# A change to a kernel

A Trainium2 kernel in Tile. Each change is traced through the code before it is run; then its result is given, and at the end why.

## The inputs

From the reference program:

~~~python
D_MODEL = 1024
BATCH = 1
SEQ = 1024
DEPTH = 2
DEC_BATCH = 8
DEC_SEQ = 8
PAST_LEN = 2048
PAGE_SIZE = 128
N_A_LAYERS = DEPTH // 2
D_MIX = D_MODEL
D_MEM = D_MODEL // 4
D_MAIN = D_MIX - D_MEM
MEM_HEADS = 4
MEM_HEAD_DIM = D_MEM // MEM_HEADS
MEM_TOKENS = 256
S5_GROUP_CH = 16
S5_GROUPS = D_MAIN // S5_GROUP_CH
S5_STATE = 64
S5_CHUNK = 128
FOX_HEAD_DIM = 64
FOX_HEADS = D_MAIN // FOX_HEAD_DIM
Q_BLOCK = 128
D_FF = 4 * D_MODEL
RMS_EPS = 1e-6
NEG_INF = -1e30
kernel_name = "yoco_s5_fox_hybrid_step"
~~~

## The kernel

This version passes the check below. Parts that the changes do not touch are left out, as marked.

~~~python
import math
from contextlib import ExitStack, nullcontext
import concourse.bass as bass
import concourse.tile as tile
from concourse import mybir
from concourse._compat import with_exitstack
F32 = mybir.dt.float32
F32R = mybir.dt.float32r
I32 = mybir.dt.int32
AF = mybir.ActivationFunctionType
ALU = mybir.AluOpType
AX = mybir.AxisListType
PSUM = bass.MemoryType.PSUM
# ... lines 14 to 16 left out
NC = len(CH)
CN = 272
# ... lines 19 to 38 left out
def yoco_step(ctx: ExitStack, tc: tile.TileContext, I, O, upto=99, dbg=None):
    nc = tc.nc
    V, S, G, PE, SY = nc.vector, nc.scalar, nc.gpsimd, nc.tensor, nc.sync
# ... lines 42 to 54 left out
    class Place:
        def __init__(self, area, lo, hi):
            self.t, self.o, self.hi = area, lo, hi
        def words(self, n):
            self.o += n
            assert self.o <= self.hi, (self.o, self.hi)
            return Place(self.t, self.o - n, self.o)
        def sub(self, o, n):
            assert self.o + o + n <= self.hi
            return Place(self.t, self.o + o, self.o + o + n)
        def at(self, shape, dt=F32):
            n = math.prod(shape[1:])
            assert self.o + n <= self.hi, (shape, self.o, self.hi)
            return shaped(self.t.tile[0:shape[0], self.o:self.o + n], shape, dt)
        def __call__(self, shape, dt=F32):
            return self.words(math.prod(shape[1:])).at(shape, dt)
        def ring(self, n, size):
            return Ring([self.words(size) for _ in range(n)])
    class Ring:
        def __init__(self, places):
            self.p, self.i = places, 0
        def __call__(self, shape, dt=F32):
            self.i += 1
            return self.p[(self.i - 1) % len(self.p)].at(shape, dt)
# ... lines 79 to 113 left out
        SY.dma_start(out=t, in_=I[name])
# ... lines 115 to 123 left out
    sq0 = flex.words(3 * 768)
    sq = Ring([sq0.sub(768 * i, 768) for i in range(3)])
    rs0 = flex.words(3 * 384)
    rsr = Ring([rs0.sub(384 * i, 384) for i in range(3)])
    nt0 = flex.words(4 * 432)
    nt = Ring([nt0.sub(432 * i, 432) for i in range(4)])
# ... lines 130 to 151 left out
    def mm(out, a, b, first, last):
        PE.matmul(out, a, b, start=first, stop=last)
# ... lines 154 to 204 left out
        V.tensor_tensor(t, rs, rs, op=ALU.mult)
        V.scalar_tensor_tensor(t, ps[:, :w], EPS, t, op0=ALU.add, op1=ALU.mult)
        V.tensor_scalar(t, t, -0.5, 1.5, op0=ALU.mult, op1=ALU.add)
        V.tensor_tensor(rs, rs, t, op=ALU.mult)
# ... lines 209 to 223 left out
        V.tensor_scalar(t, t, MAGIC, None, op0=ALU.subtract)
        V.scalar_tensor_tensor(x, t, -LN2_H, x, op0=ALU.mult, op1=ALU.add)
        V.scalar_tensor_tensor(x, t, -LN2_L, x, op0=ALU.mult, op1=ALU.add)
        V.tensor_scalar(ni, t, 127.0, None, op0=ALU.add)
        V.tensor_scalar(ni, ni, 23, None, op0=ALU.logical_shift_left)
# ... lines 229 to 231 left out
        V.scalar_tensor_tensor(out, out, 1.0, ni.bitcast(F32), op0=ALU.add, op1=ALU.mult)
    def after(ins):
        return tc.issue_after(ins.ins) if ins else nullcontext()
# ... lines 235 to 243 left out
    def out_proj(ys, w, hs, done, ins=None):
        Pq[:] = phase_mlp()
        more = [Pq[i].sub(WT * j, WT).at([128, 8, 128], F32R) for i in (2, 3) for j in range(2)]
# ... lines 247 to 279 left out
    def operands(b11, b12, b21, b22, extra, put, which=(0, 1, 2, 5, 6)):
# ... lines 281 to 298 left out
    def weight_ops(src, cells, sh, more=False):
# ... lines 300 to 303 left out
        SY.dma_start(out=raw, in_=src[0])
# ... lines 305 to 312 left out
        at = turn["at"]
        r = [wr[j].at([128, 2, *sh], F32R) for j in at]
# ... lines 315 to 318 left out
        if more:
            r.append(wr[turn["free"]].at([128, 2, *sh], F32R))
            put(7, a21)
        G.tensor_tensor(a22, a21, a22, op=ALU.add)
        G.tensor_tensor(a21, a11, a21, op=ALU.subtract)
        G.tensor_tensor(a11, a22, a11, op=ALU.subtract)
# ... lines 325 to 327 left out
        G.tensor_tensor(a12, a12, a11, op=ALU.subtract)
# ... lines 329 to 331 left out
    def seven(lhs, rhs, nk, gs, tmp, out):
        s1, u2, u4 = (t[:, gs] for t in tmp)
        def product(i):
            n = turn["bank"] = (turn["bank"] + 1) % 3
            v = shaped(banks[:, 1024 * n:1024 * n + 1024], [128, 2, 512], F32)[:, :, 0:CN]
            for g in range(gs.start, gs.stop):
                for k in range(nk):
                    mm3(v[:, g], *lhs(i, k), *rhs(i, g, k), k == 0, k == nk - 1)
            return v[:, gs]
        S.activation(s1, product(0), AF.Copy)
        yield
        V.tensor_tensor(u2, product(1), s1, op=ALU.add)
# ... lines 344 to 346 left out
        V.tensor_tensor(u4, product(3), u2, op=ALU.add)
# ... lines 348 to 350 left out
        V.tensor_tensor(u2, p, u2, op=ALU.add)
# ... lines 352 to 356 left out
    def by_turns(*seqs):
        for _ in zip(*seqs):
            tick()
    def mlp_norm(h, c, gi):
        w = CH[c][1]
        last = c == NC - 1
        s1 = rms_sums(h, w)
        SY.dma_start(out=hmid[c], in_=h)
        x = h
        def rest():
            rs = rms_scale(s1, w)
            if last:
# ... lines 369 to 371 left out
            else:
                V.tensor_tensor(x, h, rs[:, None, :].broadcast_to([128, 8, w]), op=ALU.mult)
# ... lines 374 to 381 left out
            if last:
# ... lines 383 to 389 left out
            elif not last:
                operands(*b, nt0.at([128, 4, w]), put, (1, 5))
                held.append(lambda: operands(*b, None, put, (6,)))
            else:
# ... lines 394 to 396 left out
                held.append(lambda: operands(*b, setA[0].at([128, 4, w]), put, (1, 6)))
        defer(2, rest)
    def mlp(l, hs, done, each=None):
        sh = [128, 2, CN]
        tmps = Ring([setA[i].sub(544 * j, 544) for i, j in
                     ((3, 0), (2, 0), (1, 1), (3, 1), (2, 1), (1, 2), (1, 3), (3, 2), (3, 3), (1, 0))])
        first = Ring([setA[i].sub(544 * j, 544) for i, j in
                      ((0, 0), (0, 1), (0, 2), (0, 3), (1, 2), (1, 3), (1, 0))])
        hl = Ring([setA[i].sub(1088 * j, 1088) for i, j in ((2, 1), (0, 0), (0, 1))])
        hl4 = [hl.p[i] for i in (0, 1, 2, 0)]
        late = []
        def up_weights(j, more=False):
# ... lines 409 to 411 left out
        hring = Ring(hplace)
        residual = setC[0]
        loads = []
        def load_on(to, src):
            with after(loads[-1]) if loads else nullcontext():
                loads.append(SY.dma_start(out=to, in_=src))
        def to_hidden(j, q):
# ... lines 419 to 423 left out
            if b < 7:
                operands(q[0][0], q[0][1], q[1][0], q[1][1], tmps(sh), put)
                return
            for (m, n), place in zip(((0, 0), (1, 1), (0, 1), (1, 0)), hl4):
# ... lines 428 to 432 left out
                if late:
                    load_operands(late.pop(0))
# ... lines 435 to 438 left out
        def next_operands(b):
            t = [hring([128, 2, 2, 2 * CN], F32R) for _ in range(7)]
# ... lines 441 to 447 left out
        for n, j in enumerate(jorder):
            take = tmps if n else first
            tmp = [take(sh) for _ in range(3)]
            q = [[take(sh) for _ in range(2)] for _ in range(2)]
            for gs in (slice(0, 1), slice(1, 2)) if n < 2 else (slice(0, 2),):
                if n == 0 and gs.start:
                    continue
                def out(m, n, ps, u):
                    x = q[m][n][:, gs]
# ... lines 457 to 459 left out
                by_turns(seven(lambda i, k: (W[i][:, 0, k, :], W[i][:, 1, k, :]),
                               lambda i, g, k: (xop(i, g)[:, 0, k, :], xop(i, g)[:, 1, k, :]), 4, gs, tmp, out))
# ... lines 462 to 476 left out
            else:
# ... lines 478 to 480 left out
                late[:] = [(4, 5, 6)]
                hl4 = [hl.p[1], hl.p[0], hl.p[2], setA[1].sub(1088, 1088)]
# ... lines 483 to 485 left out
        small = joined([sq0, rs0])
        tmps = Ring([small.sub(544 * i, 544) for i in range(6)])
        for b in range(7):
# ... lines 489 to 494 left out
            for d in range(2):
                if b + d:
                    W = down_weights(b, d)
                def down(e):
# ... lines 499 to 505 left out
                    return seven(lambda i, k: (W[i][:, 0, e, k, :], W[i][:, 1, e, k, :]),
                                 lambda i, g, k: tuple(ops[i][:, k, x, CN * g:CN * g + CN] for x in range(2)),
                                 2, slice(0, 2), [tmps(sh) for _ in range(3)], out)
# ... lines 509 to 511 left out
                for e in range(2):
                    m0 = 4 * d + 2 * e
                    by_turns(down(e))
                    if 0 < b < 5:
                        for m in range(m0, m0 + 2):
                            hc = hs[b - 1][:, m, :]
                            G.tensor_tensor(hc, hc, hr[:, m, :], op=ALU.add)
        ebank = Banks([0, 1, 2, 3, 4, 5, 6])
        hc = []
        for k in range(4):
            t = Pq[k].at([128, 2, T], F32R)
            SY.dma_start(out=t.bitcast(F32), in_=hcnv[k])
            hc.append(t)
        W = [wall(I["w_down"][l, 7, i], [128, 4, 256]) for i in range(4)]
        for c, (t0, w) in enumerate(CH):
            for m in range(8):
                H, L = W[m // 2]
                ms = slice(128 * (m % 2), 128 * (m % 2) + 128)
                ps = ebank([128, 512])
                for k in range(4):
                    x = hc[k][:, :, t0:t0 + w]
                    mm3(ps[:, :w], H[:, k, ms], L[:, k, ms], x[:, 0, :], x[:, 1, :], k == 0, k == 3)
                r = hs[c][:, m, :]
# ... lines 535 to 537 left out
            done(hs[c], c)
# ... lines 539 to 544 left out
    hscr = [dt_(f"hscr{c}", [128, 8, w]) for c, (_, w) in enumerate(CH)]
# ... lines 546 to 555 left out
    def make_ev_qmem(l, first, ring):
        def ev(i, c, ps, w):
            t = ring([128, w])
            S.activation(t, ps, AF.Copy, scale=0.125)
            SY.dma_start(out=qmscr[l][:, i - first, CH[c][0]:CH[c][0] + w], in_=t)
        return ev
    def mem_attn(l, pf, pr, mb, oring, ys_to=None, extra=None):
        kb0, qr0, qf0, pw0 = pr.words(2048), pr.words(1024), pf.words(512), pf.words(3072)
        kb = [kb0.sub(1024 * i, 1024).at([128, 2, 512], F32R) for i in range(2)]
        qr = Ring([qr0.sub(256 * i, 256) for i in range(4)])
        qfr = Ring([qf0.sub(256 * i, 256) for i in range(2)])
        prr = Ring([pw0.sub(1024 * i, 1024) for i in range(2)])
        kt, vt = (pw0.sub(2048 + 512 * i, 512).at([128, 2, 256]) for i in range(2))
        SY.dma_start(out=kt, in_=mkscr[l])
        SY.dma_start(out=vt, in_=mvscr[l])
        G.memset(kb0.at([128, 2048], F32R).bitcast(F32), 0.0)
        for e in range(2):
            es = slice(64 * e, 64 * e + 64)
            cs = slice(256 * e, 256 * e + 256)
            split(kb[0][es, :, cs], kb[1][es, :, cs], kt[es])
        if extra:
            kvr = [extra.words(512) for _ in range(8)]
            sp, qs, qb = (x.at(d) for x, d in ((pw0.sub(2048, 512), [128, 2, 2, 128]), (kvr[7], [128, 2, 64]),
                                              (pf.words(512), [128, 8, 2, 32])))
        else:
            kvr = [pw0.sub(512 * i, 512) for i in (0, 1, 2, 3, 5)]
            ys, qb = pf([128, 2, 64]), pw0.sub(2048, 512).at([128, 8, 2, 32])
            sp, qs = qf0.at([128, 2, 2, 128]), qr0.at([128, 2, 64], F32R).bitcast(F32)
        kvr = Ring(kvr)
        so = sp.rearrange("p b m k -> p (b m k)")[:, 0:256]
        def samples():
            SY.dma_start(out=qs, in_=qmscr[l][:, :, 1024:1088])
            G.memset(qb, 0.0)
            for a in range(2):
                for e in range(2):
                    es = slice(64 * e, 64 * e + 64)
                    h = 2 * a + e
                    G.tensor_copy(qb[es, :, a, 8 * h:8 * h + 8],
                                  qs[es, a, :].rearrange("p (s n) -> p n s", s=8))
# ... lines 595 to 602 left out
            for g in range(2):
                ps = mb([128, 256])
                for a in range(2):
                    for n in range(4):
                        mm(ps[32 * n:32 * n + 32, :], qb[:, 4 * g + n, a, :], kc[4 * g + n][:, a, :], a == 0, a == 1)
                load_next(4)
                st = stats([128, 12])
                V.tensor_reduce(st[:, 0:1], ps, axis=AX.X, op=ALU.max, negate=True)
# ... lines 611 to 619 left out
                for n in range(4):
                    for m in range(2):
                        mm(po[32 * n:32 * n + 32, :], sp[:, 1, m, 32 * n:32 * n + 32], vc[4 * g + n][:, m, :],
# ... lines 623 to 628 left out
                for a in range(2):
                    for e in range(2):
                        es = slice(64 * e, 64 * e + 64)
                        src = tp[es, a, :, 2 * a + e, :]
                        to = [x.rearrange("p (s n) -> p n s", s=8)[:, 4 * g:4 * g + 4, :] for x in (
                            [x[es, 6 + a, SAM] for x in ys_to] if ys_to else [ys[es, a, :]])]
# ... lines 635 to 642 left out
        for b in range(8):
            qf = qfr([128, 2, 128])
            SY.dma_start(out=qf, in_=qmscr[l][:, :, 128 * b:128 * b + 128])
            qh = [qr([128, 2, 128], F32R) for _ in range(2)]
            split(qh[0], qh[1], qf)
            o = oring([128, 2, 128])
            for a in range(2):
# ... lines 650 to 653 left out
                V.tensor_reduce(st[:, 0:2], ps, axis=AX.X, op=ALU.max, negate=True)
                pw = prr([128, 2, 4, 128])
                p = pw[:, 0].rearrange("p (e t) m -> p e (t m)", e=2)
# ... lines 657 to 662 left out
                for i in range(4):
                    PE.transpose(tp[:, i, :], pw[:, 0, i, :], ident)
                if a:
                    S.activation(pw[:, 1], tp, AF.Copy)
                else:
                    V.tensor_copy(pw[:, 1], tp)
                po = mb([128, 128])
                for m in range(2):
                    for e in range(2):
                        h = 2 * a + e
                        mm(po[64 * e:64 * e + 64, :], vt[:, m, 64 * h:64 * h + 64], pw[:, 1, 2 * e + m, :],
                           m == 0, m == 1)
                S.activation(o[:, a, :], po, AF.Copy)
                if a:
                    SY.dma_start(out=ymscr[l][:, :, 128 * b:128 * b + 128], in_=o)
                if extra and b > 1:
                    next(sm, None)
                yield
        for _ in sm:
            yield
    def load_ym(l, c, w=None):
        xH, xL = pair(c)
        t0, w = CH[c][0], w or CH[c][1]
        t = sq([128, 2, w])
        SY.dma_start(out=t, in_=ymscr[l][:, :, t0:t0 + w])
        split(xH[:, 6:8, 0:w], xL[:, 6:8, 0:w], t)
    ones_m = top([128, 128])
    V.memset(ones_m, 1.0 / 1024.0)
    epst, hpi, one1 = top([128, 1]), top([128, 1]), top([128, 1])
    V.memset(epst, EPS)
    V.memset(hpi, math.pi / 2)
# ... lines 694 to 702 stand in the diff
    prm, tg, jg = pp([128, 72]), pp([128, 9]), pp([128, 24])
    SY.dma_start(out=prm, in_=I["s5_alog"])
    gains = const("gains", [128, 6, 8])
    dmas = []
    def halves(srcs, Hs, Ls, shape=(128, 4, 256), raws=wf[2:4]):
        r = []
        for kh in range(2):
            raw, H, L = raws[kh].at(shape), Hs[kh].at(shape, F32R), Ls[kh].at(shape, F32R)
            dmas.append(SY.dma_start(out=raw, in_=srcs[kh]))
            split(H, L, raw, G if kh else V)
            r.append((H, L))
        return r
    def mem_load(Hs, Ls):
        return zip(*halves([I["memT"][:, 4 * kh:4 * kh + 4, :] for kh in range(2)], Hs, Ls))
    mH, mL = mem_load(wr[4:6], wr[6:8])
    SY.dma_start(out=tg, in_=I["tgrid"])
    SY.dma_start(out=jg, in_=I["jgrid"])
    ident = const("ident", [128, 128])
    causal = const("causal", [128, 128])
    def mem_keys(l, e):
        return [wtwo(I["w_mk"][l, m], [128, 8, 128], e) for m in range(2)]
    def mem_keys_of(l, kvring, wk):
        kt = kvring([128, 2, 256])
        for m in range(2):
# ... lines 727 to 731 left out
            S.activation(kt[:, m, :], ps[:, :256], AF.Copy)
        SY.dma_start(out=O["mkT"][l], in_=kt)
        SY.dma_start(out=mkscr[l], in_=kt)
    def mem_values_of(l, kvring, wv):
        vt = kvring([128, 2, 256])
        for mt in range(2):
            ps = dbank([128, 512])
            sl = slice(128 * mt, 128 * mt + 128)
            for k in range(8):
                a, b = k // 4, k % 4
                mm3(ps[:, :256], mH[a][:, b, sl], mL[a][:, b, sl],
                    wv[a][0][:, b, :], wv[a][1][:, b, :], k == 0, k == 7)
            S.activation(vt[:, mt, :], ps[:, :256], AF.Copy)
        SY.dma_start(out=O["mv"][l], in_=vt)
        SY.dma_start(out=mvscr[l], in_=vt)
# ... lines 747 to 752 left out
    wide = Ring([nt0.sub(768 * i, 768) for i in range(2)])
    def norm0(c):
        w = CH[c][1]
        ps = nbank([128, 512])
        for i in range(4):
            t = wide([128, 2, w])
            S.activation(t, hx[c][:, 2 * i:2 * i + 2, :], AF.Square)
            for j in range(2):
                mm(ps[:, :w], ones_m, t[:, j, :], i + j == 0, i + j == 4)
# ... lines 762 to 765 left out
    wk1 = halves([I["w_mk"][1, m] for m in range(2)],
                 *([x.sub(1024 * i, 1024) for i in range(2)] for x in rest_), [128, 8, 128], wf[0:2])
    after_x = dmas[-1]
    wv = halves([I["w_mv"][0, kh] for kh in range(2)],
                *([x.sub(3072, 1024), x.sub(4096, 1024)] for x in rest_))
    hx += [load_x(c, after_x) for c in range(1, NC)]
    kvr = Ring([u3.sub(0, 512), u3.sub(512, 512)])
    norm0(0)
    mem_keys_of(0, kvr, wk)
    wv1 = halves([I["w_mv"][1, kh] for kh in range(2)], [rest_[0].sub(2048, 1024), wr[2]],
                 [rest_[1].sub(2048, 1024), wr[3]])
# ... lines 777 to 783 left out
    def trig(e, sin_o, cos_o, grid, wh, wl, ph, t):
        e.tensor_tensor(ph, grid, wh, op=ALU.mult)
        V.tensor_scalar(t, ph, MAGIC, MAGIC, op0=ALU.add, op1=ALU.subtract)
        e.tensor_tensor(ph, ph, t, op=ALU.subtract)
        e.tensor_tensor(t, grid, wl, op=ALU.mult)
        e.tensor_tensor(ph, ph, t, op=ALU.add)
        V.tensor_scalar(t, ph, MAGIC, MAGIC, op0=ALU.add, op1=ALU.subtract)
        e.tensor_tensor(ph, ph, t, op=ALU.subtract)
        V.tensor_scalar(ph, ph, 0.49999997, -0.49999997, op0=ALU.min, op1=ALU.max)
        S.activation(sin_o, ph, AF.Sin, scale=TWO_PI)
        V.scalar_tensor_tensor(t, ph, -1.0, ph, op0=ALU.mult, op1=ALU.max)
        S.activation(cos_o, t, AF.Sin, scale=-TWO_PI, bias=hpi)
    cmask = pp([128, 16])
    SY.dma_start(out=cmask, in_=I["cmask"])
    s5d = pp([128, 6])
    SY.dma_start(out=s5d, in_=I["s5_d"])
# ... lines 800 to 802 left out
    V.tensor_tensor(x1, ar, dt, op=ALU.mult)
    V.tensor_tensor(th, ai, dt, op=ALU.mult)
    V.tensor_scalar(t1, th, 1.0 / TWO_PI, MAGIC, op0=ALU.mult, op1=ALU.add)
    V.tensor_scalar(t1, t1, MAGIC, None, op0=ALU.subtract)
# ... lines 807 to 811 left out
    V.tensor_tensor(t1, th, rhf, op=ALU.subtract)
    wh, wl = tiny(), tiny()
    V.tensor_scalar(t2, rhf, IT_L, None, op0=ALU.mult)
    V.scalar_tensor_tensor(t2, t1, 1.0 / TWO_PI, t2, op0=ALU.mult, op1=ALU.add)
    V.tensor_scalar(t1, rhf, IT_H, None, op0=ALU.mult)
    V.tensor_tensor(wh, t1, t2, op=ALU.add)
    V.tensor_scalar(wh, wh, 24.0, 24.0, op0=ALU.add, op1=ALU.subtract)
    V.tensor_tensor(wl, t1, wh, op=ALU.subtract)
    V.tensor_tensor(wl, wl, t2, op=ALU.add)
    wh8, wl8 = tiny(), tiny()
    V.tensor_scalar(t1, wh, 8.0, None, op0=ALU.mult)
    V.tensor_scalar(t2, t1, MAGIC, MAGIC, op0=ALU.add, op1=ALU.subtract)
    V.tensor_tensor(wh8, t1, t2, op=ALU.subtract)
    V.tensor_scalar(wl8, wl, 8.0, None, op0=ALU.mult)
    sh = [128, 9, 24]
    tgb = tg[:, :, None].broadcast_to(sh)
    def rowb(a):
        return a[:, None, :].broadcast_to(sh)
    are, aim, mag = pp(sh), pp(sh), pp(sh)
    tmp = early([128, 2, 9, 24])
    q1, q2 = tmp[:, 0], tmp[:, 1]
    V.tensor_tensor(q1, tgb, rowb(x1), op=ALU.mult)
    expacc(mag, q1, q2, early([128, 9, 24], I32))
# ... lines 835 to 849 stand in the diff
    trig(V, ts_, tc_, jg[:, None, :].broadcast_to(sh3), wh8[:, :, None].broadcast_to(sh3),
         wl8[:, :, None].broadcast_to(sh3), t3[:, 0], t3[:, 1])
    cr, ci, den = pp([128, 24]), pp([128, 24]), tiny()
    V.tensor_tensor(den, ar, ar, op=ALU.mult)
    V.tensor_tensor(t1, ai, ai, op=ALU.mult)
    V.tensor_tensor(den, den, t1, op=ALU.add)
    V.reciprocal(den, den)
    V.tensor_scalar(t1, are[:, 7, :], 1.0, None, op0=ALU.subtract)
    V.tensor_tensor(cr, t1, ar, op=ALU.mult)
    V.tensor_tensor(t2, aim[:, 7, :], ai, op=ALU.mult)
    V.tensor_tensor(cr, cr, t2, op=ALU.add)
    V.tensor_tensor(cr, cr, den, op=ALU.mult)
    V.tensor_tensor(ci, aim[:, 7, :], ar, op=ALU.mult)
# ... lines 863 to 905 stand in the diff
        def pw(a):
# ... lines 907 to 917 stand in the diff
            for i in range(4):
# ... lines 919 to 946 stand in the diff
        SY.dma_start(out=kscr[q], in_=kp.rearrange("p t c -> p (t c)"))
        M = mring([128, 8, 128], F32R).bitcast(F32)
# ... lines 949 to 969 stand in the diff
            z = zr([128, 8, 34])
            n = 34 if c < NC - 1 else 26
            S.activation(z[:, :, 0:n].rearrange("p s j -> p j s"),
                         ps[:, 0:8 * n].rearrange("p (j s) -> p j s", s=8), AF.Copy)
            if c == NC - 1:
                S.activation(z[:, :, 26:34], ps[:, SAM].rearrange("p (s n) -> p s n", s=8), AF.Copy)
            S.dma_start(out=zscr[q].rearrange("s p j -> p s j")[:, :, 34 * c:34 * c + 34], in_=z)
        dense([I["w_in0"][q0 + i] for i in range(n)], xn, ev_z, wtwo)
        r = []
        for q in range(q0, q0 + n):
            U = uring[q % 3]
            U = U.at([128, 8, 136]) if q % 3 else U.at([128, 8, 136], F32R).bitcast(F32)
            SY.dma_start(out=U, in_=zscr[q].rearrange("s (c g) j -> (s c) g j", g=8))
            r.append(U)
        return r
# ... lines 985 to 991 stand in the diff
            for r in range(2):
                for h in range(2):
                    mm(ps[64 * h:64 * h + 64, r, 136 * pr:136 * pr + 136],
                       P[:, pr, r, 64 * h:64 * h + 64], U[:, 4 * hh + 2 * pr + h, :], True, True)
# ... lines 996 to 1003 stand in the diff
        V.tensor_tensor(B[:, :, :, 0:127], dd, Es[:, None, :, 1:128].broadcast_to(s4), op=ALU.mult)
        G.memset(X[:, :, :, 0:1], 0.0)
        V.tensor_tensor(X[:, 0, :, 1:128], A[:, 0, :, 0:127], B[:, 1, :, 0:127], op=ALU.add)
        V.tensor_tensor(X[:, 1, :, 1:128], A[:, 1, :, 0:127], B[:, 0, :, 0:127], op=ALU.subtract)
        for a in range(2):
            m8 = mag[:, 0, 2 * u + a:2 * u + a + 1].broadcast_to([128, 128])
            for r in range(2):
# ... lines 1011 to 1051 stand in the diff
                us.extend(s5_in(q + 3))
            yield
    left = units()
    for _ in range(QM):
        next(left)
    dense([I["w_in0"][6], I["w_in0"][7]], xn, make_ev_qmem(0, 0, zr), wtwo, each=lambda: next(left, None))
    for _ in left:
        pass
    f1, f2 = nt([128, 2, 24, 9]), nt([128, 2, 24, 9])
    s9 = [128, 2, 24, 9]
    V.tensor_tensor(f1, h9, are[:, 0, :][:, None, :, None].broadcast_to(s9), op=ALU.mult)
    V.tensor_tensor(f2, h9, aim[:, 0, :][:, None, :, None].broadcast_to(s9), op=ALU.mult)
    V.tensor_tensor(d9, d9, f1, op=ALU.add)
    V.tensor_tensor(d9[:, 0], d9[:, 0], f2[:, 1], op=ALU.subtract)
    V.tensor_tensor(d9[:, 1], d9[:, 1], f2[:, 0], op=ALU.add)
    SY.dma_start(out=O["s5f"], in_=d9)
    if upto == 2:
        return
    SY.dma_start(out=bgl, in_=I["b_glu"])
    V.tensor_scalar(bgl, bgl, 0.5, None, op0=ALU.mult)
    pf, pr = phase("glu", 4096, 2048 + 1024 + 1536)
    ga = joined(setA)
    zring = ga.sub(0, 2176).ring(2, 1088)
    extra = ga.words(4096)
    raws = ga.words(6 * 768)
    gring = Ring([raws.sub(384 * i, 384) for i in range(12)])
    wr_ = joined(wr)
    gwp = [wr_.sub(768 * i, 768) for i in range(10)] + [pr.words(768) for _ in range(2)]
    yx = [pair(c) for c in range(NC)]
    gw, gi = [], None
    for i in range(6):
        raw = raws.sub(768 * i, 768).at([128, 6, 128])
        SY.dma_start(out=raw, in_=I["w_glu"][i])
# ... lines 1085 to 1087 left out
        gw.append((H, L))
    for q in range(6):
        zs = zring([128, 8, 136])
        zi = SY.dma_start(out=zs, in_=yscr[q].rearrange("(t c) g j -> (c g) t j", c=16))
        for c in range(NC):
            sl = [x[:, q, :].rearrange("p (t j) -> p t j", t=8) for x in yx[c]]
            split(sl[0], sl[1], zs[:, :, 34 * c:34 * c + 34])
    with after(zi):
        SY.dma_start(out=pidx, in_=I["page_rows"])
        SY.dma_start(out=hrow, in_=I["head_rows"])
# ... lines 1098 to 1104 left out
    def past_sums():
        for i in range(2):
            V.tensor_tensor_scan(fp[i], one1[0:96, :].broadcast_to([96, 1024]), fp[i],
                                 0.0 if i == 0 else fp[0][:, 1023:1024], op0=ALU.mult, op1=ALU.add)
        V.tensor_copy(fe, fp[1][:, 1023:1024])
        for i in range(2):
            V.tensor_scalar(fp[i], fp[i], fe[:, 0:1], None, op0=ALU.subtract)
            SY.dma_start(out=fpast[:, 1024 * i:1024 * i + 1024], in_=fp[i])
    mem = mem_attn(0, pf, pr, Banks([2, 3, 4, 5, 6]), rsr, yx[NC - 1], extra)
    for c, (t0, w) in enumerate(CH):
        if c == 2:
            with after(gi):
                past_rows()
        if c == 3:
            with after(vi):
# ... lines 1120 to 1122 left out
        for m in range(6):
# ... lines 1124 to 1127 left out
            t = nt([128, w])
            y = gring([128, w])
            S.activation(t, ps[:, :w], AF.Tanh, scale=0.5, bias=bgl[:, m:m + 1])
            V.tensor_tensor(y, xH[:, m, :].bitcast(F32), xL[:, m, :].bitcast(F32), op=ALU.add)
            vi = V.scalar_tensor_tensor(y, t, 1.0, y, op0=ALU.add, op1=ALU.mult)
            held.append(y)
# ... lines 1134 to 1143 left out
    hs = [load_x(c, zi) for c in range(NC)]
    for c in range(NC):
        load_ym(0, c, 208 if c == NC - 1 else None)
    out_proj(yx, I["w_out"][0], hs, lambda h, c: mlp_norm(h, c, 2), zi)
# ... lines 1148 to 1152 left out
    sums = [sq.p[2].sub(384 * (c % 2), 384) for c in range(NC)]
    two = Ring(sq.p[0:2])
    def add_square(r, c, m):
# ... lines 1156 to 1159 left out
        else:
            t = nt([128, w])
            S.activation(t, r, AF.Square)
            V.tensor_tensor(a, a, t, op=ALU.add)
    def summed(c):
        w = CH[c][1]
        ps = nbank([128, 512])
        mm(ps[:, :w], ones_m, sums[c].at([128, w]), True, True)
        return ps
    def mlp0_done(h, c):
        SY.dma_start(out=hscr[c], in_=h)
        ps = summed(c)
        def rest():
            w = CH[c][1]
            rs = rms_finish(ps, w, nt([128, w]))
            for i in range(4):
                t, k = two([128, 2, w]), slice(2 * i, 2 * i + 2)
                V.tensor_tensor(t, h[:, k, :], rs[:, None, :].broadcast_to([128, 2, w]), op=ALU.mult)
                split(xn[c][0][:, k, :], xn[c][1][:, k, :], t, (V, G)[i % 2])
        defer(4, rest)
    mlp(0, hs, mlp0_done, add_square)
# ... lines 1181 to 1183 left out
    ev_qm = make_ev_qmem(1, 0, nt)
    def ev_q1(i, c, ps, w):
        t = nt([128, w])
        S.activation(t, ps, AF.Copy, scale=0.125)
        n = min(w, 1024 - CH[c][0])
        SY.dma_start(out=qtscr[i0 + i][:, CH[c][0]:CH[c][0] + n], in_=t[:, 0:n])
# ... lines 1190 to 1195 left out
    flo, fhi = fa.words(3712), fa
    mem = mem_attn(1, Place(flo.t, flo.o, flo.hi), fr.sub(0, 3072), Banks([2, 3, 4, 5, 6]), sq)
# ... lines 1198 to 1204 left out
    for _ in mem:
        pass
    ptr, vring, oring = flo.ring(2, 192), flo.ring(3, 768), flo.ring(1, 256)
    vsr, ver = fr.ring(2, 1024), fr.ring(2, 512)
    sk = joined(setA)
    sring = sk.ring(2, 2048)
    kring = sk.ring(3, 1536)
    qbp = [p.words(768) for p in (fhi, flo)]
# ... lines 1213 to 1216 left out
    vring.p.append(fhi.words(768))
    qs = vring.p[3].at([128, 6, 64])
    for a in range(6):
        SY.dma_start(out=qs[:, a, :], in_=qsscr[a])
    SY.dma_start(out=ptab, in_=I["page_table"].rearrange("(o b) p -> o (b p)", o=1))
    for i in range(2):
        t = qb[i]
        G.memset(t, 0.0)
        for a in range(6):
            for e in range(2):
                es = slice(64 * e, 64 * e + 64)
                o = 8 * ((2 * a + e) % 4)
                G.tensor_copy(t[es, :, a, o:o + 8],
                              qs[es, a, :].rearrange("p (s n) -> p n s", s=8)[:, 4 * i:4 * i + 4, :])
    nphys = I["cache_kT"].shape[0]
    pages = []
    def page(b, j, dst, src):
        with tc.issue_after(pages[-6].ins) if len(pages) >= 6 else nullcontext():
            r = SY.value_load(ptab[0:1, 16 * b + j:16 * b + j + 1], min_val=0, max_val=nphys - 1)
        pages.append(SY.dma_start(out=dst, in_=src[bass.ds(r, 1)].rearrange("o p f -> p (o f)")))
    sbank, obank = Banks([2]), Banks([4])
    def samples_past():
        scs = {}
        def keys(b, u):
# ... lines 1241 to 1248 left out
            for i in range(2):
                for t in range(3):
                    mm(ps[32 * t:32 * t + 32], qb[b // 4][:, b % 4, 2 * t + i, :], kt[:, :, 2 * t + i, :],
                       i == 0, i == 1)
            cs = scs[b][:, 256 * u:256 * u + 256]
            V.tensor_tensor_reduce(cs, ps.rearrange("p a k -> p (a k)"), cs, 1.0, -3.0e38,
                                   ALU.subtract, ALU.max, pmax[:, b, u:u + 1])
        def weights(b):
            V.tensor_reduce(mneg[:, b:b + 1], pmax[:, b, :], axis=AX.X, op=ALU.max, negate=True)
# ... lines 1258 to 1263 left out
        for b in range(8):
            po = obank([96, 256])
            for u in range(8):
# ... lines 1267 to 1270 left out
                pt = ptr([128, 2, 96])
                if u % 2:
                    S.activation(pt, tp[:, :, 0:96], AF.Copy)
                else:
                    V.tensor_copy(pt, tp[:, :, 0:96])
                for j in range(2):
                    vt = vring([128, 768])
                    page(b, 2 * u + j, vt, I["cache_v"])
                    for t in range(3):
                        mm(po[32 * t:32 * t + 32], pt[:, j, 32 * t:32 * t + 32], vt[:, 256 * t:256 * t + 256],
# ... lines 1281 to 1297 left out
    SY.dma_start(out=bfb, in_=I["b_f"])
    for j in range(3):
        W = [wall(I["w_vf"][j, kh], [128, 4, 260], gain=gains[:, 4, 4 * kh:4 * kh + 4]) for kh in range(2)]
        for b in range(9):
            t0 = 128 * b if b < 8 else 960
            ls_ = slice(t0, t0 + 128)
# ... lines 1304 to 1308 left out
            t = nt([128, 256])
            S.activation(t, ps[:, 0:256], AF.Copy)
            V.tensor_copy(lg[:, b, 4 * j:4 * j + 4], ps[:, 256:260])
            cs = slice(256 * j, 256 * j + 256)
# ... lines 1313 to 1323 left out
    V.tensor_tensor(lg, lg, bfb[:, None, :].broadcast_to([128, 9, 12]), op=ALU.add)
    ltt = sq0.at([128, 5, 9, 12])
# ... lines 1326 to 1328 left out
    V.tensor_scalar(lt[2], lt[1], 2.0, None, op0=ALU.add)
    V.reciprocal(lt[2], lt[2])
    V.tensor_tensor(lt[0], lt[1], lt[2], op=ALU.mult)
    V.tensor_tensor(lt[1], lt[0], lt[0], op=ALU.mult)
# ... lines 1333 to 1335 left out
    V.scalar_tensor_tensor(lt[2], lt[2], 1.0, lt[0], op0=ALU.add, op1=ALU.mult)
    V.tensor_scalar(lg, lg, 0.0, None, op0=ALU.min)
    V.scalar_tensor_tensor(lg, lt[2], -2.0, lg, op0=ALU.mult, op1=ALU.add)
    SY.dma_start(out=O["logf"], in_=lg)
    F, FH, NF = (sq0.sub(o, 1024).at([12, 1024], d) for o, d in ((0, F32), (1024, F32R), (1024, F32)))
    tbank = Banks([5, 6, 7])
    for i in range(2):
# ... lines 1343 to 1345 left out
        V.tensor_tensor_scan(F[:, 512 * i:512 * i + 512], one1[0:12, :].broadcast_to([12, 512]),
# ... lines 1347 to 1349 left out
    S.activation(FH, F, AF.Copy)
    V.tensor_tensor(FL, F, FH.bitcast(F32), op=ALU.subtract)
    SY.dma_start(out=fscr[0], in_=NF)
    SY.dma_start(out=fscr[1], in_=F)
    S.activation(NF, NF, AF.Copy, scale=-1.0)
    S.activation(F, F, AF.Copy, scale=-1.0)
    SY.dma_start(out=fscr[2], in_=NF)
    SY.dma_start(out=fscr[3], in_=F)
# ... lines 1358 to 1362 left out
    SY.dma_start(out=cscr, in_=cn.rearrange("p s n -> p (s n)"))
    def ev_k(i, c, ps, w):
        t = nt([128, w])
        S.activation(t, ps, AF.Copy)
        t0 = CH[c][0]
        SY.dma_start(out=O["kT"][:, i, t0:t0 + w], in_=t)
        SY.dma_start(out=ktscr[i][:, t0:t0 + w], in_=t)
    for i in range(6):
        dense([I["w_k"][i]], xn, lambda _, c, ps, w, i=i: ev_k(i, c, ps, w), gained(4), each=lambda: step(RATE[1]))
    hlr = [Ring([x[c].sub(6 * CH[c][1], 512) for c in range(NC)]) for x in (setB, setC)]
    wfl = joined(wf[2:4])
    xring = Ring(wf[0:2])
    pring = Ring([sq0.sub(0, 1024), sq0.sub(1024, 1024), rs0, wfl.words(1024), wfl.words(1024)])
    yr = Ring([nt0.sub(256 * i, 256) for i in range(6)])
# ... lines 1377 to 1379 left out
    for e in range(2):
        a_ = [wr[4 * e + i].at([128, 1024], F32R) for i in range(4)]
        r1, r2 = 64 - 64 * e, 96 - 64 * e
        os_ = slice(64 - 64 * e, 128 - 64 * e)
# ... lines 1384 to 1387 left out
        aug.append((a_, r1, r2))
    def fox_head(a, e, tq, tk):
        t, r1, r2 = aug[e]
        h = 2 * a + e
        es = slice(64 * e, 64 * e + 64)
        for hf in range(2):
            cs = slice(512 * hf, 512 * hf + 512)
            split(t[0][es, cs], t[1][es, cs], tq[es, cs], G)
            split(t[2][es, cs], t[3][es, cs], tk[es, cs], G)
        for i, (d, r) in enumerate(((t[0], r2), (t[1], r2), (t[2], r1), (t[3], r1))):
            SY.dma_start(out=d[r:r + 1, :].bitcast(F32), in_=fscr[i, h:h + 1, :])
    def fox_rows(a, e, b):
        t = aug[e][0]
        L = 128 * b + 128
        qs_ = slice(128 * b, L)
# ... lines 1403 to 1408 left out
        for i, k0 in enumerate(range(0, L, cut)):
# ... lines 1410 to 1415 left out
            V.tensor_reduce(st[:, i:i + 1], ps[:, :n], axis=AX.X, op=ALU.max, negate=True)
            parts.append((ps, k0, n))
# ... lines 1418 to 1427 left out
    def fox_values(a, e, j, p, vs):
        es, os_ = (slice(64 * i, 64 * i + 64) for i in (e, 1 - e))
        for c in range(j + 1):
            tb = tfbank([128, 2, 256])
            for k in range(2):
                for i in range(2):
                    PE.transpose(tb[:, k, 128 * i:128 * i + 128], p[i][:, 2 * c + k, :], ident)
            H, L = (r([128, 2, 256], F32R) for r in hlr)
            split(H, L, tb)
            if c == 0:
                o = ofs([128, 256])
            for k in range(2):
                mm(o, vs[:, 2 * c + k, :], H[:, k, :], c + k == 0, False)
                mm(o, vs[:, 2 * c + k, :], L[:, k, :], False, c == j and k == 1)
            yield
        t, y = yr([128, 256]), yr([128, 256])
        S.activation(t[es], o[os_], AF.Copy)
        V.tensor_tensor(y[es], o[es], t[es], op=ALU.add)
# ... lines 1446 to 1451 left out
    def fox_load(a):
        tq, tk = xring([128, 1024]), xring([128, 1024])
        SY.dma_start(out=tq, in_=qtscr[a])
        SY.dma_start(out=tk, in_=ktscr[a][:, 0:1024])
# ... lines 1456 to 1458 left out
        SY.dma_start(out=v.bitcast(F32), in_=vsplit[:, :, h, :])
# ... lines 1460 to 1482 left out
        for _ in vals:
# ... lines 1484 to 1486 left out
    for _ in past:
# ... lines 1488 to 1495 left out
        SY.dma_start(out=kn[:, a, :], in_=ktscr[a][:, 960:1088])
    SY.dma_start(out=vn, in_=vscr)
    SY.dma_start(out=cb, in_=bass.AP(tensor=cscr.tensor, offset=cscr.offset, ap=[[64, 12], [0, 8], [1, 64]]))
    SY.dma_start(out=cq, in_=cscr.rearrange("h (s n) -> (h s) n", s=8))
    SY.dma_start(out=smk, in_=I["smask"])
# ... lines 1501 to 1524 left out
    for g in range(2):
# ... lines 1526 to 1530 left out
        pt = ptn([128, 4, 96])
# ... lines 1532 to 1540 left out
        for i in range(2):
# ... lines 1542 to 1544 left out
            for e in range(2):
                es = slice(64 * e, 64 * e + 64)
# ... lines 1547 to 1551 left out
    hs = []
    for c in range(NC):
        h = chunk(setA, c)
        SY.dma_start(out=h, in_=hscr[c])
# ... lines 1556 to 1582 left out
def _layout(x):
# ... lines 1584 to 1587 left out
    def st(w):
        K, M = w.shape
# ... lines 1590 to 1592 left out
    def mv(w, nw):
        K, M = w.shape
        return c(w.reshape(K // 512, 4, 128, M // nw, nw).transpose(3, 0, 2, 1, 4))
    A = {}
    X = np.concatenate([f["x_prompt"][0], f["x_sample"].transpose(1, 0, 2).reshape(64, 1024)], 0)
# ... lines 1598 to 1630 left out
    pr = lambda a: a.reshape(24, 2, 64, *a.shape[2:]).transpose(1, 2, 0, *range(3, a.ndim + 1)).reshape(128, 24, *a.shape[2:])
# ... lines 1632 to 1641 left out
    h0 = np.stack([f["state_s5_re"][0], f["state_s5_im"][0]])
# ... lines 1643 to 1655 left out
    I = {k: nc.dram_tensor("in_" + k, v.shape, mybir.dt.from_np(v.dtype), kind="ExternalInput").ap()
         for k, v in arrays.items()}
# ... lines 1658 to 1677 left out
~~~

## The check

Each version is built for the chip and then run in the instruction-level simulator with its race detector on. The run must end, and the outputs must be finite and agree with the reference within bounds. A version can fail by a data race, a semaphore race, a deadlock, NaN or inf, wrong values, a read of memory that it has not written, or a refusal by the build. The simulator fills memory that was never written with NaN and refuses most reads of bytes that still belong to an earlier tile. Tile gives a tile its slot at its first write; tiles of one tag take their slots in the order in which the code first writes them, while other ready work may be reordered; a deadlock over slots is found when the kernel is built.

## Change 1, to the kernel above

~~~diff
--- before.py
+++ after.py
@@ -694,9 +694,10 @@
     V.memset(one1, 1.0)
     pp, _ = phase("prep", P_WORDS)
     late = joined(setA)
-    Pr, Er = late.ring(3, 1024), late.ring(3, 512)
-    abr, xring = late.ring(2, 1024), late.ring(2, 512)
+    Pr, Er = late.ring(3, 1024), Ring([late.words(1024), sq0.sub(0, 1024)])
+    abr, xring = late.ring(2, 1088), late.ring(2, 512)
     qring = Ring(wf[2:4] + [late.words(1024)])
+    etr = [nt0.sub(1200, 512)]
     u3 = pp.words(1088)
     scr = pp.words(2560)
     early = scr.sub(0, 2560)
@@ -835,15 +836,10 @@
     trig(V, aim, are, tgb, rowb(wh), rowb(wl), q1, q2)
     V.tensor_tensor(are, are, mag, op=ALU.mult)
     V.tensor_tensor(aim, aim, mag, op=ALU.mult)
-    W1, W2 = pp([128, 8, 48]), pp([128, 8, 48])
+    Wr, Wi = pp([128, 24, 8]), pp([128, 24, 8])
     for t in range(8):
-        for h in range(2):
-            hs = slice(64 * h, 64 * h + 64)
-            r, i = are[hs, 7 - t, :], aim[hs, 7 - t, :]
-            S.activation(W1[0:64, t, h::2], r, AF.Copy)
-            S.activation(W1[64:128, t, h::2], i, AF.Copy, scale=-1.0)
-            G.tensor_copy(W2[0:64, t, h::2], i)
-            G.tensor_copy(W2[64:128, t, h::2], r)
+        S.activation(Wr[:, :, t], are[:, 7 - t, :], AF.Copy)
+        S.activation(Wi[:, :, t], aim[:, 7 - t, :], AF.Copy)
     tc_, ts_ = pp([128, 24, 24]), pp([128, 24, 24])
     t3 = early([128, 2, 24, 24])
     sh3 = [128, 24, 24]
@@ -863,43 +859,41 @@
     V.tensor_tensor(t2, t1, ai, op=ALU.mult)
     V.tensor_tensor(ci, ci, t2, op=ALU.subtract)
     V.tensor_tensor(ci, ci, den, op=ALU.mult)
-    bd = pp([128, 4, 2, 32])
+    bb = pp([128, 6, 2, 4, 16])
+    bc = u3.at([128, 6, 2, 4, 16])
+    SY.dma_start(out=bc, in_=I["s5_b"].rearrange("q p r a c -> p q r a c"))
+    tb = rs0.at([128, 6, 4, 16])
+    crb, cib = (x.rearrange("p (q a) -> p q a", a=4)[:, :, :, None].broadcast_to([128, 6, 4, 16]) for x in (cr, ci))
+    V.tensor_tensor(bb[:, :, 0], crb, bc[:, :, 0], op=ALU.mult)
+    V.tensor_tensor(tb, cib, bc[:, :, 1], op=ALU.mult)
+    V.tensor_tensor(bb[:, :, 0], bb[:, :, 0], tb, op=ALU.subtract)
+    V.tensor_tensor(bb[:, :, 1], crb, bc[:, :, 1], op=ALU.mult)
+    V.tensor_tensor(tb, cib, bc[:, :, 0], op=ALU.mult)
+    V.tensor_tensor(bb[:, :, 1], bb[:, :, 1], tb, op=ALU.add)
+    bd = pp([128, 2, 4, 32])
     G.memset(bd, 0.0)
     kp = pp([128, 15, 16])
     G.memset(kp, 0.0)
-    bcr, ccr, c0r = pp.ring(2, 128), pp.ring(2, 256), pp.ring(1, 128)
-    bbr, tbr, tar = Ring([sq0.sub(2176, 128)]), Ring([rs0.sub(1088, 64)]), scr.ring(1, 512)
-    ptr, tqr, etr = scr.ring(1, 1024), scr.ring(1, 512), scr.ring(1, 512)
+    ccr = pp.ring(2, 128)
+    tar, ptr, tqr = scr.ring(1, 512), scr.ring(1, 1024), scr.ring(1, 512)
+    etr.append(scr.words(512))
     h9, d9 = pp([128, 2, 24, 9]), pp([128, 2, 24, 9])
-    h0 = nt.p[3].at([128, 48, 8])
-    zr = Ring(nt.p[0:3])
+    hsm = nt0.sub(816, 384).at([128, 2, 24, 8])
+    zr = Ring([nt0.sub(272 * i, 272) for i in range(3)])
     wl_ = joined(wr[4:8])
     mring = wl_.ring(3, 1024)
     uring = [wl_, rs0, u3]
-    sgr = Ring([sq0.sub(544 * i, 544) for i in range(2)])
     yr = Ring([sq0.sub(1088 + 544 * i, 544) for i in range(2)])
     mbank, sbank, ybank = Banks([6, 7]), Banks([2]), Banks([4, 5])
     def prep(q):
         p0 = 4 * q
         prs = slice(p0, p0 + 4)
-        bc = bcr([128, 2, 4, 16])
-        SY.dma_start(out=bc, in_=I["s5_b"][q])
-        cc = ccr([128, 2, 8, 16])
-        SY.dma_start(out=cc, in_=I["s5_c"][q])
-        bb = bbr([128, 2, 4, 16])
-        tb = tbr([128, 4, 16])
-        crb = cr[:, prs, None].broadcast_to([128, 4, 16])
-        cib = ci[:, prs, None].broadcast_to([128, 4, 16])
-        V.tensor_tensor(bb[:, 0], crb, bc[:, 0], op=ALU.mult)
-        V.tensor_tensor(tb, cib, bc[:, 1], op=ALU.mult)
-        V.tensor_tensor(bb[:, 0], bb[:, 0], tb, op=ALU.subtract)
-        V.tensor_tensor(bb[:, 1], crb, bc[:, 1], op=ALU.mult)
-        V.tensor_tensor(tb, cib, bc[:, 0], op=ALU.mult)
-        V.tensor_tensor(bb[:, 1], bb[:, 1], tb, op=ALU.add)
+        cc = ccr([128, 2, 4, 16])
         for h in range(2):
             hs = slice(64 * h, 64 * h + 64)
-            for r in range(2):
-                S.activation(bd[64 * r:64 * r + 64, :, h, 16 * h:16 * h + 16], bb[hs, r], AF.Copy)
+            SY.dma_start(out=cc[hs], in_=I["s5_c"][q][hs].rearrange("p r (a h) c -> p h r a c", h=2)[:, h])
+            S.activation(bd[hs, :, :, 16 * h:16 * h + 16], bb[hs, q], AF.Copy)
+        S.activation(cc[:, 1], cc[:, 1], AF.Copy, scale=-1.0)
         P = Pr([128, 2, 512])
         pt = ptr([128, 4, 2, 8, 16])
         ta = tar([128, 4, 8, 16])
@@ -907,11 +901,11 @@
             return a[:, 1:9, prs].rearrange("p s a -> p a s")[:, :, :, None].broadcast_to([128, 4, 8, 16])
         def mt(a):
             return a[:, :, None, :].broadcast_to([128, 4, 8, 16])
-        V.tensor_tensor(pt[:, :, 0], pw(are), mt(bb[:, 0]), op=ALU.mult)
-        V.tensor_tensor(ta, pw(aim), mt(bb[:, 1]), op=ALU.mult)
+        V.tensor_tensor(pt[:, :, 0], pw(are), mt(bb[:, q, 0]), op=ALU.mult)
+        V.tensor_tensor(ta, pw(aim), mt(bb[:, q, 1]), op=ALU.mult)
         V.tensor_tensor(pt[:, :, 0], pt[:, :, 0], ta, op=ALU.subtract)
-        V.tensor_tensor(pt[:, :, 1], pw(are), mt(bb[:, 1]), op=ALU.mult)
-        V.tensor_tensor(ta, pw(aim), mt(bb[:, 0]), op=ALU.mult)
+        V.tensor_tensor(pt[:, :, 1], pw(are), mt(bb[:, q, 1]), op=ALU.mult)
+        V.tensor_tensor(ta, pw(aim), mt(bb[:, q, 0]), op=ALU.mult)
         V.tensor_tensor(pt[:, :, 1], pt[:, :, 1], ta, op=ALU.add)
         for u in range(2):
             ps = mbank([128, 4, 128])
@@ -919,28 +913,24 @@
                 PE.transpose(ps[:, i, :],
                              pt[:, 2 * u + i // 2, i % 2].rearrange("p s c -> p (s c)"), ident)
             S.activation(P[:, u], ps.rearrange("p a b -> p (a b)"), AF.Copy)
-        Q = qring([128, 8, 8, 16])
-        c0 = c0r([128, 8, 16])
+        Q = qring([128, 2, 4, 8, 16])
         def wt(a):
-            return a[:, :, 8 * q:8 * q + 8].rearrange("p t g -> p g t")[:, :, :, None].broadcast_to([128, 8, 8, 16])
+            return a[:, prs, :, None].broadcast_to([128, 4, 8, 16])
         def ct(i):
-            return cc[:, i][:, :, None, :].broadcast_to([128, 8, 8, 16])
-        G.tensor_tensor(Q, wt(W1), ct(0), op=ALU.mult)
+            return cc[:, i][:, :, None, :].broadcast_to([128, 4, 8, 16])
         for i in range(2):
-            gs = slice(4 * i, 4 * i + 4)
+            G.tensor_tensor(Q[:, i], wt(Wr), ct(i), op=ALU.mult)
             tq = tqr([128, 4, 8, 16])
-            G.tensor_tensor(tq, wt(W2)[:, gs], ct(1)[:, gs], op=ALU.mult)
-            G.tensor_tensor(Q[:, gs], Q[:, gs], tq, op=ALU.subtract)
-        S.activation(c0[0:64], cc[0:64, 0], AF.Copy)
-        S.activation(c0[64:128], cc[64:128, 1], AF.Copy, scale=-1.0)
+            G.tensor_tensor(tq, wt(Wi), ct(1 - i), op=ALU.mult)
+            G.tensor_tensor(Q[:, i], Q[:, i], tq, op=ALU.subtract if i else ALU.add)
+        Q = Q.rearrange("p r a t c -> p r a (t c)")
         ps = mbank([128, 128])
         for pr in range(4):
             o = ps[32 * pr:32 * pr + 32]
-            for h in range(2):
-                mm(o[:, 0:16], bd[:, pr, h, :], c0[:, 2 * pr + h, :], h == 0, h == 1)
-            for h in range(2):
-                mm(o[:, 16:128], bd[:, pr, h, :],
-                   Q[:, 2 * pr + h, 0:7, :].rearrange("p t c -> p (t c)"), h == 0, h == 1)
+            for r in range(2):
+                mm(o[:, 0:16], bd[:, r, pr, :], cc[:, r, pr, :], r == 0, r == 1)
+            for r in range(2):
+                mm(o[:, 16:128], bd[:, r, pr, :], Q[:, r, pr, 0:112], r == 0, r == 1)
         S.activation(kp[:, 7:15, :].rearrange("p t c -> p (t c)"), ps, AF.Copy)
         V.scalar_tensor_tensor(kp[:, 7, :], cmask, s5d[:, q:q + 1], kp[:, 7, :],
                                op0=ALU.mult, op1=ALU.add)
@@ -949,21 +939,21 @@
         kv = kscr[q].rearrange("(g c) x -> c g x", c=16)
         for s in range(8):
             SY.dma_start(out=M[16 * s:16 * s + 16], in_=kv[:, :, 112 - 16 * s:240 - 16 * s])
-        return P, M, Q.rearrange("p g t c -> p g (t c)")
-    def phases_of(u):
-        E = Er([128, 2, 2, 8, 16])
-        t = etr([128, 2, 2, 8, 16])
-        us = slice(2 * u, 2 * u + 2)
-        sh = [128, 2, 8, 16]
+        return P, M, Q
+    def phases_of(q):
+        E = Er([128, 2, 4, 8, 16])
+        sh = [128, 4, 8, 16]
+        t = [x.at(sh) for x in etr]
+        us = slice(4 * q, 4 * q + 4)
         (cl, ch), (sl, sh_) = ((x[:, us, None, 0:16].broadcast_to(sh), x[:, us, 16:24, None].broadcast_to(sh))
                                for x in (tc_, ts_))
         V.tensor_tensor(E[:, 0], ch, cl, op=ALU.mult)
-        V.tensor_tensor(t[:, 0], sh_, sl, op=ALU.mult)
-        V.tensor_tensor(E[:, 0], E[:, 0], t[:, 0], op=ALU.subtract)
+        V.tensor_tensor(t[0], sh_, sl, op=ALU.mult)
+        V.tensor_tensor(E[:, 0], E[:, 0], t[0], op=ALU.subtract)
         G.tensor_tensor(E[:, 1], sh_, cl, op=ALU.mult)
-        G.tensor_tensor(t[:, 1], ch, sl, op=ALU.mult)
-        G.tensor_tensor(E[:, 1], E[:, 1], t[:, 1], op=ALU.add)
-        return [x.rearrange("p a x y -> p a (x y)") for x in (E[:, 0], E[:, 1])]
+        G.tensor_tensor(t[1], ch, sl, op=ALU.mult)
+        G.tensor_tensor(E[:, 1], E[:, 1], t[1], op=ALU.add)
+        return E.rearrange("p e a x y -> p e a (x y)")
     def s5_in(q0, n=1):
         def ev_z(i, c, ps, w):
             q = q0 + i
@@ -985,7 +975,7 @@
     def s5_unit(q, hh, U, P, M, Q, E):
         u = 2 * q + hh
         P = P[:, hh].rearrange("p (a r x) -> p a r x", a=2, r=2)
-        Ec, Es = E
+        Ec, Es = (E[:, i, 2 * hh:2 * hh + 2] for i in range(2))
         o = 512 * 2
         ps = shaped(banks[:, o:o + 1024], [128, 2, 512], F32)
         for pr in range(2):
@@ -996,8 +986,8 @@
         d = ps[:, :, 0:272].rearrange("p r (a j) -> p r a j", a=2)
         S.activation(d9[:, :, 2 * u:2 * u + 2, :], d[:, :, :, 127:136], AF.Copy)
         s4 = [128, 2, 2, 127]
-        ab = abr([128, 2, 2, 2, 128])
-        A, B = ab[:, 0], ab[:, 1]
+        ab = abr([128, 2, 2, 2, 136])
+        As, A, B = ab[:, 0], ab[:, 0, :, :, 0:128], ab[:, 1, :, :, 0:128]
         X = xring([128, 2, 2, 128])
         dd = d[:, :, :, 0:127]
         V.tensor_tensor(A[:, :, :, 0:127], dd, Ec[:, None, :, 1:128].broadcast_to(s4), op=ALU.mult)
@@ -1011,41 +1001,39 @@
                 V.tensor_tensor_scan(X[:, r, a], m8, X[:, r, a], 0.0, op0=ALU.mult, op1=ALU.add)
         s5b = [128, 2, 2, 128]
         G.tensor_tensor(A, X, Ec[:, None].broadcast_to(s5b), op=ALU.mult)
-        V.tensor_tensor(B, X, Es[:, None].broadcast_to(s5b), op=ALU.mult)
-        Sg = sgr([128, 4, 136])
-        Sv = Sg.rearrange("p (a h) j -> p h a j", h=2)
-        for h in range(2):
-            hs = slice(64 * h, 64 * h + 64)
-            V.tensor_tensor(Sv[0:64, h, :, 0:128], A[hs, 0], B[hs, 1], op=ALU.subtract)
-            G.tensor_tensor(Sv[64:128, h, :, 0:128], A[hs, 1], B[hs, 0], op=ALU.add)
+        V.tensor_tensor(B[:, 0], X[:, 0], Es, op=ALU.mult)
+        V.scalar_tensor_tensor(B[:, 1], X[:, 1], -1.0, Es, op0=ALU.mult, op1=ALU.mult)
         hc = slice(2 * u, 2 * u + 2)
-        G.tensor_tensor(h9[:, 0, hc, 0:1], A[:, 0, :, 127:128], B[:, 1, :, 127:128], op=ALU.subtract)
+        G.tensor_tensor(h9[:, 0, hc, 0:1], A[:, 0, :, 127:128], B[:, 1, :, 127:128], op=ALU.add)
         G.tensor_tensor(h9[:, 1, hc, 0:1], A[:, 1, :, 127:128], B[:, 0, :, 127:128], op=ALU.add)
-        S.activation(Sg[:, :, 128:136], h0[:, 4 * u:4 * u + 4, :], AF.Copy)
+        S.activation(As[:, :, :, 128:136], hsm[:, :, 2 * u:2 * u + 2, :], AF.Copy)
         Y = yr([128, 4, 136])
         for i in range(2):
             ps2 = ybank([128, 272])
-            for g in (2 * i, 2 * i + 1):
-                o = ps2[:, 136 * (g % 2):136 * (g % 2) + 136]
-                mm(o, M[:, 4 * hh + g, :], U[:, 4 * hh + g, :], True, False)
-                mm(o, Q[:, 4 * hh + g, :], Sg[:, g, :], False, True)
+            for h in range(2):
+                g, hs = 4 * hh + 2 * i + h, slice(64 * h, 64 * h + 64)
+                o = ps2[:, 136 * h:136 * h + 136]
+                mm(o, M[:, g, :], U[:, g, :], True, False)
+                for r in range(2):
+                    mm(o[:, 0:128], Q[hs, r, 2 * hh + i], B[hs, 1 - r, i], False, False)
+                for r in range(2):
+                    mm(o, Q[hs, r, 2 * hh + i], As[hs, r, i], False, r == 1)
             S.activation(Y[:, 2 * i:2 * i + 2, :].rearrange("p b j -> p (b j)"), ps2, AF.Gelu_apprx_tanh)
         S.dma_start(out=yscr[q][:, 4 * hh:4 * hh + 4, :], in_=Y)
-    SY.dma_start(out=h0, in_=I["s5_h0g"])
+    SY.dma_start(out=hsm, in_=I["s5_h0p"])
     tabs = [prep(0)]
     us = s5_in(0, 2)
-    es = [phases_of(0), phases_of(1)]
+    es = [phases_of(0)]
     tabs.append(prep(1))
     us += s5_in(2)
     def units():
         for u in range(12):
             q, hh = u // 2, u % 2
             if u == 2:
-                with after(dmas[-1]):
-                    SY.dma_start(out=h9[:, :, :, 1:9], in_=I["s5_h0p"])
-            s5_unit(q, hh, us[q], *tabs[q], es[u])
-            if u < 10:
-                es.append(phases_of(u + 2))
+                S.activation(h9[:, :, :, 1:9], hsm, AF.Copy)
+            s5_unit(q, hh, us[q], *tabs[q], es[q])
+            if hh == 0 and q < 5:
+                es.append(phases_of(q + 1))
             if hh == 0 and q < 4:
                 tabs.append(prep(q + 2))
             if hh and q < 3:
~~~

### Trace

**Step 1. The hunks.**
- H1: `Er` becomes two places of 1024 words (`late`, `sq0[0:1024]`), `abr` grows to 1088, `etr[0]` is `nt0[1200:1712]`.
- H2: `W1`, `W2` become `Wr`, `Wi` [128,24,8], with state on the partitions.
- H3: `bb` is computed once through `u3` and `rs0`; `bd` becomes [128,2,4,32]; `cc` becomes [128,2,4,16], with `cc[:, 1]` negated; `hsm` is `nt0[816:1200]`; `zr` is three places of 272.
- H4: `pt` reads `bb[:, q]`.
- H5: `Q` becomes [128,2,4,8,16]; the kernel matmuls sum over r.
- H6: `phases_of` works per q on four pairs.
- H7, H8: `Ec`, `Es` are sliced; `ab` is widened to 136.
- H9: `Sg` is removed; each output of `ps2` takes five matmuls, four with K=64 at `hs`; `h9[..., 1:9]` is copied from `hsm`.

**Step 2. Space.** `late` held 3072+1536+2048+1024+1024 = 8704 words and now holds 3072+1024+2176+1024+1024 = 8320. In `pp`, `W1`/`W2` gave back 768, and the rings shrank from 896 to 256. `Wr`/`Wi` take 384 and `bb` takes 768. The net is 512 words fewer. `scr` holds 512+1024+512+512 = 2560, its size. `nt0` holds 1728 words, and the ranges 0:816, 816:1200 and 1200:1712 are disjoint. In `sq0`, `E` at 0:1024 stays below `yr` at 1088:2176. `bc` needs 768 of 1088 words and `tb` 384 of 1152. No assertion in `Place` fires.

**Step 3. Aliases.** Can a new place be overwritten while live? `u3` serves `kvr`, then `bc`, then `U` for q%3 = 2. `rs0` serves `tb`, then `U` for q%3 = 1. `bb` is finished in program order before `prep(0)` and `s5_in`. `wide` covers `nt0[0:1536]`, but the `norm0` calls after c=0 are left out. `hsm` is last read in unit 11, and `f1`, `f2` take `nt` places only after `for _ in left`. `ev_qmem` uses `zr`, below word 816.

`Er` ring: `es[0]` takes slot 0. At u=0 `phases_of(1)` takes slot 1, and unit 1 still reads slot 0. At u=2, after unit (1,0), `phases_of(2)` takes slot 0, whose last reader was u=1. At u=8 `phases_of(5)` takes slot 1, last read at u=7. Two slots suffice.

**Step 4. First writes.** `cc[hs]` is written for both h before the negation. `bd[hs, :, :, 16h:16h+16]` has shape [64,2,4,16], equal to `bb[hs, q]`, and the other columns keep the memset zero. `As[..., 0:128]` comes from `G.tensor_tensor(A, X, Ec...)` and `As[..., 128:136]` from `hsm`, loaded before `prep(0)`. `B[..., 0:128]` is fully rewritten, and columns 128:136 of `ab[:, 1]` are never read. All reads are covered.

**Step 5. Arithmetic.** `Q[:, 0]` = Wr·cre + Wi·(−cim) = Re(WC). `Q[:, 1]` = Wr·(−cim) − Wi·cre = −Im(WC). The old `Q` had W1·c0 − W2·c1, with rows r·cre − i·cim and −i·cre − r·cim, the same two values. The old S was re = A0 − X1·Es and im = A1 + X0·Es. Now B1 = −X1·Es, so r=0 gives Q0·(A0 + B1) and r=1 gives Q1·(A1 + B0). `h9[:, 0]` changes to add, matching the sign of B1. Group g = 4hh+2i+h matches pair 2hh+i, half h. One dependence is on host layout: the old `cc` held both halves of 8 groups on all partitions, and `[hs]...[:, h]` takes group 2a+h on half h. That agrees if the states repeat across the halves, as the old `W1` copies require. `hsm` has the layout that the old DMA put into `h9[:, :, :, 1:9]`. The values agree.

**Step 6. Written-bits.** In `prep`, the `o[:, 0:16]` group closes before the start of `o[:, 16:128]` clears the quadrant's bits. In `s5_unit`, the start matmul covers all 136 columns, so the 128-column and 136-column matmuls add. The h=1 start clears the bank's bits after the h=0 group has stopped, and the data remains. This holds.

**Step 7. Operand legality.** `Q[hs, ...]` and `B[hs, ...]`/`As[hs, ...]` both start at partition 64h, as a row tile position demands. The new VectorE ops have both inputs at partition 0 and at most three free dims. The DMAs `bc` and `cc[hs]` keep the partition in dim 0, with contiguous runs of 64 and 16 words. How the builder balances the dims of the `cc` source is not shown.

**Step 8. Row tiles into one bank.** Which PE rows write `ps2`? `ps2` is one bank, 272 columns, all 128 partitions. For i=0 the order is:
- `M` matmul, rows 0-127, columns 0:136.
- Four matmuls, rows 0-63.
- `M` matmul, rows 0-127, columns 136:272.
- Four matmuls, rows 64-127.

The old code had K=128 in every one of these matmuls. The new code has row tile 0 and row tile 64 of one 64-row tiling writing the same bank and the same quadrants. The Trainium skill, "PSUM — Partial Sum Buffer", states that different row tiles cannot access one bank at the same time, that software must synchronise them, and that disjoint columns still collide. Tile gives two TensorE instructions queue order only, which does not cover row tiles.

**Step 9. Does the middle `M` matmul separate them?** It spans all rows, so it shares rows with each neighbour. The Trainium skill, "TensorE: Matmul & The Clock Gate", states that matmuls start and end in program order and that overlap arises between different row groups. On that account no two adjacent matmuls here sit on disjoint rows within one bank: the last h=0 matmul is followed by the full-row one. Across i, `ybank` alternates banks 4 and 5, so the rows 64-127 to rows 0-63 turn also changes bank and passes a full-row matmul. Yet no semaphore stands between the h=0 and h=1 tiles. The `M` matmul of h=1 reads only `M` and `U`, long ready, and waits on nothing from h=0. On whether a full-row matmul counts as synchronisation, the Trainium skill does not say. The separation is by structure and not by a wait.

**Step 10. Removed waits.** `after(dmas[-1])` only ordered the issue of a DMA; the copy from `hsm` carries a data dependence on its load. The removed `Sg` writes ordered nothing but their own matmul. The new matmuls read `A` (GpSimd), `B` (VectorE) and `As` (ScalarE) directly, all tracked accesses.

**Step 11. Weighing.** Space, first writes, signs and written-bits all close. The riskiest new access is the pair of 64-row tiles writing `ps2`. The line that closes it is `mm(o, M[:, g, :], U[:, g, :], True, False)`, which occupies all 128 rows between the two tiles, with matmuls starting and ending in order. No certain fault is found, while a bank conflict remains possible. The forecast is a pass, with a PSUM race as the main alternative.

Verdict before the run: it passes the check (chance of passing: 57 in 100).

### Result

The version failed with a data race.

~~~text
PsumBankConflict: PSUM bank conflict (core 0): PE WRITE(banks_63) and the earlier PE WRITE(banks_63) both use PSUM bank 4, partitions 0-31, and nothing orders them: the earlier instruction is PE instruction #625 and engine PE is only synchronized with PE instructions through #577. PSUM collision: two Tensor Engine matmuls from different row tiles (stationary operands at SBUF partitions 0 and 64, tiling mode 64x128) write the same PSUM bank quadrant (partitions 0-127 and 0-127) without ordering. The PE array runs different row tiles of one tiling mode concurrently; on trn2 this is NRT error 1004 (PSUM_COLLISION) at 4 or more fp32 columns per matmul and silently wrong sums at 1-2 columns.
Prior Instruction I-1116 :  PE Matmult out=[dt.float32@banks_63_set+2048:[[4096, 128], [1, 136]]] in=[dt.float32@plain_64_set+4488:[[13584, 64], [1, 136]], dt.float32@plain_64_set+11416:[[13584, 64], [1, 128]]] start_tensor_calc=False stop_tensor_calc=True tile_size=(64, 128) tile_position=(0, 0) 
Current Instruction I-1118 :  PE Matmult out=[dt.float32@banks_63_set+2184:[[4096, 128], [1, 128]]] in=[dt.float32@plain_64_set+874408:[[13584, 64], [1, 128]], dt.float32@plain_64_set+880280:[[13584, 64], [1, 128]]] start_tensor_calc=False stop_tensor_calc=False tile_size=(64, 128) tile_position=(64, 0) 
~~~

## Trying a fix

Step 8 found this conflict. I-1116 is the h=0, r=1 `As` matmul at tile position (0, 0); I-1118 is the first h=1 `B` matmul at (64, 0). Both write bank 4 of `ps2`, and the check does not accept the full-row `M` matmul between them as ordering.

~~~diff
--- before.py
+++ after.py
@@ -1009,9 +1009,10 @@
         S.activation(As[:, :, :, 128:136], hsm[:, :, 2 * u:2 * u + 2, :], AF.Copy)
         Y = yr([128, 4, 136])
-        for i in range(2):
+        for h in range(2):
+            hs = slice(64 * h, 64 * h + 64)
             ps2 = ybank([128, 272])
-            for h in range(2):
-                g, hs = 4 * hh + 2 * i + h, slice(64 * h, 64 * h + 64)
-                o = ps2[:, 136 * h:136 * h + 136]
+            for i in range(2):
+                g = 4 * hh + 2 * i + h
+                o = ps2[:, 136 * i:136 * i + 136]
                 mm(o, M[:, g, :], U[:, g, :], True, False)
                 for r in range(2):
@@ -1019,5 +1020,5 @@
                 for r in range(2):
                     mm(o, Q[hs, r, 2 * hh + i], As[hs, r, i], False, r == 1)
-            S.activation(Y[:, 2 * i:2 * i + 2, :].rearrange("p b j -> p (b j)"), ps2, AF.Gelu_apprx_tanh)
+            S.activation(Y[:, h::2, :], ps2.rearrange("p (b j) -> p b j", b=2), AF.Gelu_apprx_tanh)
         S.dma_start(out=yscr[q][:, 4 * hh:4 * hh + 4, :], in_=Y)
     SY.dma_start(out=hsm, in_=I["s5_h0p"])
~~~

Each unit calls `ybank` twice, so h=0 should always take bank 4 and h=1 bank 5; no bank sees both row tiles. Each bank still holds 272 columns, and group i=0 stops before the start of i=1 clears bits. `Y[:, h::2, :]` keeps index 2i+h. The remaining risks are a conflict between the full-row `M` matmul and row tile 64, which the message does not report, and a value fault hidden by the race. Chance of passing: 84 in 100.

The patched version passed the check.

The run confirms that the patched version passes the check; it was not run on a chip. With one bank per row tile, it cures the fault and gives up no part of the change. That h=0 always takes bank 4 rests on the left-out `Banks` class, on Step 9's reading that `ybank` alternates, and on two calls per unit. The printed lines show no other place to mend.

## Why change 1 failed

The deciding rule is in the Trainium skill, "PSUM — Partial Sum Buffer": different row tiles must not write one bank and quadrant at once, and software must synchronise them. Before the change two groups shared `ps2` as well, but every matmul contracted over all 128 partitions, so queue order sufficed.

On the chip, overlapping writes from different row tiles into one bank and quadrant raise error 1004 at four or more fp32 columns, and these matmuls write 128 or 136. Whether the full-row matmul between them would prevent the overlap was not tested on a chip.

The trace in hindsight. Step 8 found the pair and the rule. Step 9 conceded "no semaphore stands between the h=0 and h=1 tiles". Step 11 still wrote "The line that closes it is `mm(o, M[:, g, :], U[:, g, :], True, False)`". It assumed that in-order start and end, with a full-row matmul between, amounts to synchronisation. Ordered starts and ends do not exclude overlap, and the rule asks for synchronisation by software. Two facts, both in Step 8, should have decided the forecast: one `ps2` tile takes both values of `hs`, and Tile gives the pair queue order only. The patched version changes just the first of them.

Step 2 miscounts: −768 − 640 + 384 + 768 is 256 words fewer in `pp`, not 512; its conclusion stands. Step 7 gives `bc` runs of 64 words, but `r a c` likely lie together in the source, so each run is 2·4·16 = 128 words; nothing turns on it. The trace named no second fault, and the patched version's pass shows none.

To carry over. When a change splits a contraction into matmuls on different row tiles, here with operands at partitions 0 and 64, list the PSUM bank and quadrants that each row tile writes. A bank and quadrant shared by two row tiles of one tiling mode needs a real wait or an explicit drain between them, or a separate bank per row tile; the check does not accept a full-row matmul issued between them as ordering.
